# A change to a kernel

A Trainium2 kernel in Tile. Each change is traced through the code before it is run; then its result is given, and at the end why.

## The inputs

From the reference program:

~~~python
D_MODEL = 1024
BATCH = 1
SEQ = 1024
DEPTH = 1
DEC_BATCH = 1
DEC_SEQ = 32
PAST_LEN = 2048
CHUNK = 64
N_META = 16
D_CONV = 512
CONV_WIDTH = 31
N_HEADS = 8
N_KV_HEADS = 2
HEAD_DIM = 64
D_ATTN = N_HEADS * HEAD_DIM
D_KV = N_KV_HEADS * HEAD_DIM
WINDOW = 128
WIN_CHUNKS = WINDOW // CHUNK
N_BUCKETS = 32
MAX_DISTANCE = 256
D_FF = 2816
FFN_CONV_WIDTH = 3
D_IN = 2 * D_CONV + D_ATTN + 2 * D_KV
EPS = 1e-6
NEG_INF = -1e30
kernel_name = 'hymba_conformer_swa_sink_stream_step'
_drawn_inputs = setup_inputs
def setup_inputs(seed: int = 0) -> dict:
    key = jax.random.key(seed)
    ks = jax.random.split(key, 24)
    def nrm(k, shape, s):
        return jax.random.normal(k, shape, jnp.float32) * s
    win = min(WINDOW, PAST_LEN)
    return {
        'x_prompt': nrm(ks[0], (BATCH, SEQ, D_MODEL), 1.0),
        'x_sample': nrm(ks[1], (DEC_BATCH, DEC_SEQ, D_MODEL), 1.0),
        'cache_k_meta': nrm(ks[2], (DEPTH, DEC_BATCH, N_META, N_KV_HEADS, HEAD_DIM), 1.0),
        'cache_v_meta': nrm(ks[3], (DEPTH, DEC_BATCH, N_META, N_KV_HEADS, HEAD_DIM), 1.0),
        'cache_k_win': nrm(ks[4], (DEPTH, DEC_BATCH, win, N_KV_HEADS, HEAD_DIM), 1.0),
        'cache_v_win': nrm(ks[5], (DEPTH, DEC_BATCH, win, N_KV_HEADS, HEAD_DIM), 1.0),
        'state_conv_a': nrm(ks[6], (DEPTH, DEC_BATCH, CONV_WIDTH - 1, D_CONV), 0.5),
        'state_conv_ffn': nrm(ks[7], (DEPTH, DEC_BATCH, FFN_CONV_WIDTH - 1, D_FF), 0.5),
        'meta_tokens': nrm(ks[8], (N_META, D_MODEL), 1.0),
        'rel_bias_table': nrm(ks[9], (N_BUCKETS, N_HEADS), 0.5),
        'norm_mix': 1.0 + nrm(ks[10], (DEPTH, D_MODEL), 0.05),
        'w_in': nrm(ks[11], (DEPTH, D_MODEL, D_IN), D_MODEL ** -0.5),
        'conv_dw_w': nrm(ks[12], (DEPTH, CONV_WIDTH, D_CONV), CONV_WIDTH ** -0.5),
        'conv_dw_b': nrm(ks[13], (DEPTH, D_CONV), 0.01),
        'conv_ln_g': 1.0 + nrm(ks[14], (DEPTH, D_CONV), 0.05),
        'conv_ln_b': nrm(ks[15], (DEPTH, D_CONV), 0.01),
        'attn_sinks': nrm(ks[16], (DEPTH, N_HEADS), 1.0),
        'w_out': nrm(ks[17], (DEPTH, D_CONV + D_ATTN, D_MODEL), (D_CONV + D_ATTN) ** -0.5),
        'norm_ffn': 1.0 + nrm(ks[18], (DEPTH, D_MODEL), 0.05),
        'w_up': nrm(ks[19], (DEPTH, D_MODEL, 2 * D_FF), D_MODEL ** -0.5),
        'ffn_dw_w': nrm(ks[20], (DEPTH, FFN_CONV_WIDTH, D_FF), FFN_CONV_WIDTH ** -0.5),
        'ffn_dw_b': nrm(ks[21], (DEPTH, D_FF), 0.01),
        'w_down': nrm(ks[22], (DEPTH, D_FF, D_MODEL), D_FF ** -0.5),
        'norm_final': 1.0 + nrm(ks[23], (D_MODEL,), 0.05),
    }
def setup_inputs(seed=0):
    import zlib
    import numpy as np
    out = dict(_drawn_inputs(seed))
    spreads = {}
    factors = {'conv_dw_b': 6.566, 'conv_ln_b': 8.0, 'attn_sinks': 8.0, 'ffn_dw_b': 8.0}
    for name, (base, spread) in spreads.items():
        noise = np.random.default_rng([zlib.crc32(name.encode()), seed]).standard_normal(out[name].shape)
        drawn = base * np.exp(spread * noise) if base else spread * noise
        out[name] = jnp.asarray(drawn.astype(out[name].dtype))
    for name, factor in factors.items():
        out[name] = (out[name] * factor).astype(out[name].dtype)
    return out
~~~

## The kernel

This version passes the check below. Parts that the changes do not touch are left out, as marked.

~~~python
import math
from contextlib import nullcontext
import numpy as np
import concourse.bacc as bacc
import concourse.bass as bass
import concourse.tile as tile
from concourse import mybir
from concourse.bass_utils import run_bass_kernel_spmd
F32 = mybir.dt.float32
F32R = mybir.dt.float32r
AF = mybir.ActivationFunctionType
ALU = mybir.AluOpType
PSUM = bass.MemoryType.PSUM
DRAM = bass.MemoryType.DRAM
P = 128
D = 1024
KD = D // P
NMETA = 16
SEQ = 1024
NPR = NMETA + SEQ
NS = 32
T = NPR + NS
CHUNK = 64
# ... lines 24 to 27 left out
DFF = 2816
NF = DFF // P
GF = 2
NG = NF // GF
FW = 3
# ... lines 33 to 38 left out
H0 = NMETA - 4
OB = ((H0, 336 - H0), (336, 384), (720, 352))
# ... lines 41 to 44 left out
AW = (336 - H0, 384, ACCW - 720)
# ... lines 46 to 79 left out
AH = (1, 2, 1, 3, 5, 4, 5)
AG = (('00', '02'), ('h',), ('l',), ('10',), ('12',))
AT = (1, 8)
AT2 = 13
AFE = (0, 3, 18, 19)
GXW = FW - 1 + NPR + FW - 1 + NS
GOW = GXW - (FW - 1)
GS = NPR + FW - 1
MW = NMETA + 1
SEG = 3 * CHUNK
SCW = SEG + MW
KW = SEQ + MW * (-(-SEQ // SEG))
NPRE = 10
# ... lines 93 to 98 stand in the diff
SQB = ((1, 7), (2, 7), (2, 7))
SQD = ((0, 7), (2, 7), (2, 7))
RM = ((27, 31, 41), (45, 48, 53), (56, 59, 63))
VR = 16
BW = SEG + 2 * NMETA
SSW = 128 + NS + NMETA + 1
def _offsets(sizes):
    out, at = {}, 0
    for name, n in sizes:
        out[name] = (at, n)
        at += n
    return out, at
# ... lines 111 to 117 stand in the diff
        return nc.dram_tensor(name, shape, F32, kind="ExternalOutput").ap()
    xT = din("xT", P, KD, T)
    win = din("win", 14, P, KD, P)
    woa = din("woa", 8, P, 4, P)
    woc = din("woc", 8, P, 4, P)
    wup = din("wup", NF, 2, P, KD, P)
    wdn = din("wdn", KD, P, NF, P)
    prm = din("prm", P, NPRM)
    cst = din("cst", P, 4, P)
    oh = din("oh", NB, LINE)
    tab = din("tab", NB, 8)
    snk = din("snk", 8)
    g3r = din("g3r", D)
# ... lines 131 to 134 left out
    yT = dout("yT", P, KD, T - NMETA)
# ... lines 136 to 144 left out
    cfo = dout("cfo", P, NF, 4)
    with tile.TileContext(nc, schedule_with_timeline_sim=True) as tc:
        with tc.tile_pool(name="cons", bufs=1) as cp, tc.tile_pool(name="wp", bufs=2) as wp, \
                tc.tile_pool(name="xp", bufs=1) as xp, tc.tile_pool(name="dr", bufs=1, space=DRAM) as dp:
            body(nc, tc, cp, wp, xp, dp, locals())
    return nc
def body(nc, tc, cp, wp, xp, dp, io):
# ... lines 152 to 155 left out
    def pool(name, side):
        cm = tc.tile_pool(name=name, bufs=1, side=side, reuse_waits="tile")
# ... lines 158 to 160 left out
    def new(pl, name, *shape, dt=F32):
        return pl.tile([P, *shape], dt, tag=name, name=name)
# ... lines 163 to 166 left out
    stout = cp.tile([P, NF, 4], F32, tag="stout", name="stout")
    def pcol(name, i):
        o, _ = PRM[name]
# ... lines 170 to 177 left out
    rbt = new(xp, "rb", T)
# ... lines 179 to 181 left out
    for z, name, b in ((HI, "hi", 0), (HI, "hi", 2), (LO, "lo", 2), (HI, "hi", 1), (LO, "lo", 1), (LO, "lo", 0)):
        z[b] = new(ph, f"{name}{b}", KD, TB[b][1], dt=F32R)
    cC, pc = pool("acc", "left")
    acc = new(pc, "acc", NCV, ACCW)
    cG, pg = pool("glu", "left")
    glu = new(pg, "glu", NCV, EXTW)
    def flat(v):
        return v.rearrange("p a b -> p (a b)")
    def wload(src, dma_lo=False, dst=None):
        raw = wp.tile([P, 1024], F32, tag="raw", name="raw")
        nc.sync.dma_start(raw, src)
        hi, lo = dst or (wp.tile([P, 1024], F32R, tag="whi", name="whi"),
                         wp.tile([P, 1024], F32R, tag="wlo", name="wlo"))
        nc.scalar.copy(hi, raw)
        if dma_lo:
            nc.scalar.activation(lo, raw, AF.Copy, scale=-1.0)
            nc.gpsimd.dma_start(lo, raw, accum_op=ALU.add)
        else:
            nc.vector.tensor_tensor(out=lo, in0=raw, in1=hi.bitcast(F32), op=ALU.subtract)
        return hi, lo
    def wraw(src):
        raw = wp.tile([P, 1024], F32, tag="raw", name="raw")
        nc.sync.dma_start(raw, src)
        return raw
    def wsplit(raw, dst=None, dve=False):
        hi, lo = dst or (wp.tile([P, 1024], F32R, tag="whi", name="whi"),
                         wp.tile([P, 1024], F32R, tag="wlo", name="wlo"))
        nc.scalar.copy(hi, raw)
        if dve:
            nc.vector.tensor_tensor(out=lo, in0=raw, in1=hi.bitcast(F32), op=ALU.subtract)
        else:
            nc.scalar.activation(lo, raw, AF.Copy, scale=-1.0)
            nc.gpsimd.dma_start(lo, raw, accum_op=ALU.add)
        return hi, lo
    def split(hi, lo, src):
        nc.scalar.copy(hi, src)
        nc.vector.tensor_tensor(out=lo, in0=src, in1=hi.bitcast(F32), op=ALU.subtract)
    def mm3(ps, ks, whi, wlo, xhi, xlo, first=True, last=True):
# ... lines 220 to 224 left out
    def rms_steps(sums, c, div, R, root=False):
        parts = sums if isinstance(sums, list) else [sums]
        n = parts[0].shape[-1]
        subs = list(range(0, n - P, P)) + [n - P]
        ns = len(subs)
        fold = root and ns < 3
        ss = R[:, 400:400 + ns]
        v, t, r = (stat[:, c + ns * i:c + ns * i + ns] for i in range(3))
        if root:
            r = rootr[:, :ns]
        for i, at in enumerate(subs):
            for j, z in enumerate(parts):
                nc.tensor.matmul(ss[:, i:i + 1], z[:, at:at + P], ones[:, 0:1], start=j == 0, stop=j == len(parts) - 1)
        if root:
            nc.scalar.activation(r, ss, AF.Sqrt, scale=1.0 / div, bias=eps)
        nc.vector.tensor_scalar(out=v, in0=ss, scalar1=1.0 / div, scalar2=EPS, op0=ALU.mult, op1=ALU.add)
        if root:
            nc.vector.reciprocal(r, r)
        else:
            nc.gpsimd.tensor_tensor(out=r, in0=v, in1=mhalf[:, :ns], op=ALU.pow)
        nc.vector.scalar_tensor_tensor(out=t, in0=r, scalar=-0.5, in1=r, op0=ALU.mult, op1=ALU.mult)
        nc.vector.tensor_tensor(out=t, in0=t, in1=v, op=ALU.mult)
        if not fold:
            nc.vector.scalar_tensor_tensor(out=r, in0=t, scalar=1.5, in1=r, op0=ALU.add, op1=ALU.mult)
# ... lines 249 to 256 left out
        for i, at in enumerate(subs):
# ... lines 258 to 266 left out
        nc.scalar.activation(hi, x, AF.Copy, scale=g)
        nc.vector.scalar_tensor_tensor(out=lo, in0=x, scalar=g, in1=hi.bitcast(F32), op0=ALU.mult, op1=ALU.subtract)
    diag = [cp.tile([P, P], F32, tag=f"diag{i}", name=f"diag{i}") for i in range(4)]
    cPS = tc.tile_pool(name="psA", bufs=1, space=PSUM, reuse_waits="tile")
    pa = cPS.__enter__()
    spots = []
    def mmt():
        if spots:
            return pa.tile([P, 512], F32, tag=spots[-1], name=spots.pop())
        return pa.tile([P, 512], F32, tag="mm", name="mm", bufs=3)
# ... lines 277 to 283 left out
    for b, (t0, n) in enumerate(TB):
        if b == 0:
            pre = [[wp.tile([P, 1024], F32 if t == "raw" else F32R, tag=t, name=t) for t in ("raw", "whi", "wlo")]
                   for c in range(2)]
        for k in range(0, KD, 2):
            if b == 0 and k % 4 == 0:
                for c in range(2):
                    raw, hi, lo = (z[:, k * P:k * P + 512] for z in pre[c])
# ... lines 292 to 294 left out
        if b == 0:
            pre = [z[1:] for z in pre]
# ... lines 297 to 306 left out
        for _ in range(2):
# ... lines 308 to 363 left out
    def chain_taps(n):
        for _ in range(n):
# ... lines 366 to 369 left out
            at = T - (a1 - a0)
# ... lines 371 to 385 left out
        with tc.high_priority(offset=-1000000):
# ... lines 387 to 400 left out
    def bias_setup():
# ... lines 402 to 408 left out
        line = pa.tile([P, 512], F32, tag="s2", name="line", bufs=2)
# ... lines 410 to 416 left out
        t2 = acc[:, 2, 0:4 * BW]
# ... lines 418 to 422 left out
        t3 = acc[:, 3, :]
# ... lines 424 to 457 left out
        for i in range(3):
            at = i * CHUNK + NMETA
# ... lines 460 to 483 left out
    slot = [0]
# ... lines 485 to 487 left out
        ps = mmt()[:, :n]
# ... lines 489 to 498 left out
    def in_evac(c, b, ps):
# ... lines 500 to 530 left out
        else:
# ... lines 532 to 538 left out
            at = 0
            if b == 0:
                qput(qm[:, q, H0:], H0, NMETA)
                at = NMETA
# ... lines 543 to 564 left out
        while pend and pend[0][1] in ready:
# ... lines 566 to 572 left out
        for ps in in_mm(b, w, lead(c, b)):
# ... lines 574 to 587 left out
    def v_rows():
# ... lines 589 to 592 left out
        for dst, off, cs in ((va, 0, [[0]] + [range(i, min(i + 4, NCH)) for i in range(1, NCH, 4)]),
                             (vb, 128, [[1]] + [range(i, min(i + 4, NCH)) for i in range(2, NCH, 4)])):
            for cc in cs:
                vt = pa.tile([P, 512], F32, tag="s2", name="vt", bufs=2)
                for i, c in enumerate(cc):
                    at, n = window(c)
# ... lines 599 to 608 left out
        for ps in zip(*(in_mm(b, pre[c]) for c, b in step)):
# ... lines 610 to 618 left out
    raws = []
# ... lines 620 to 622 left out
    def take(dst=None, dve=False):
# ... lines 624 to 641 left out
    for _ in bias_steps:
        pass
    for _ in vr:
# ... lines 645 to 651 left out
    for f in (SEQ - 128, SEQ - 64):
        at = f + MW * (f // SEG + 1)
# ... lines 654 to 826 left out
    def after_glu():
# ... lines 828 to 835 left out
        for step in AG:
            for op in step:
                if op == "h":
                    raw = raws.pop(0)
                    hi, lo = (wp.tile([P, 1024], F32R, tag=t, name=t) for t in ("whi", "wlo"))
# ... lines 841 to 855 left out
    def ah_mm(m2, i, b):
        hi, lo = woav[m2][i]
        ps = mmt()[:, :OB[b][1]]
# ... lines 859 to 883 left out
    for _ in range(PF):
# ... lines 885 to 902 left out
        for _ in range(min(FILL[i], left)):
# ... lines 904 to 921 left out
    for _ in later:
        pass
    for _ in ahs:
# ... lines 925 to 927 left out
    def ln(b):
# ... lines 929 to 943 left out
        for p in range(1, NCV):
            nc.vector.tensor_tensor(out=zs[0], in0=zs[0], in1=zs[p], op=ALU.add)
        yield LNW[2]
        rms = rms_steps(zs[0], 27 + (b % 2) * 9, DCONV, mu)
        next(rms)
        squared.append(b)
        yield LNW[3]
        next(rms)
        yield LNW[4]
        R = next(rms)
        for p in range(NCV):
            nc.vector.tensor_tensor(out=a[p], in0=a[p], in1=R, op=ALU.mult)
        yield LNW[5]
        for p in range(NCV):
            nc.scalar.activation(a[p], a[p], AF.Silu, scale=pcol("lg", p), bias=pcol("lb", p))
        yield LNW[6]
        while not CVH:
            yield 1
        for p in range(NCV):
            with tc.high_priority(offset=-1000000) if b else nullcontext():
                for lo_, hi_, o in pieces(b, 0, SOFF, OB):
                    split(CVH[b][:, p, lo_:hi_], CVL[b][:, p, lo_:hi_], acc[:, p, o:o + hi_ - lo_])
# ... lines 966 to 969 left out
    ticks, begun, due = [0], [], []
    def tick():
        ticks[0] += 1
        for b, g in enumerate(lns):
            if len(due) == b:
                if ticks[0] < LN0 or begun and ticks[0] < begun[-1] + LNS or any(t[0] <= b for t in tapq):
                    return
                begun.append(ticks[0])
                due.append(ticks[0])
            if ticks[0] >= due[b]:
                due[b] = ticks[0] + next(g, 1000)
    whl, wres, squared, CVH, CVL = {}, [], [], [], []
    def open_cv():
# ... lines 983 to 985 left out
        for b, (t0, n) in enumerate(OB):
            CVH.append(new(pd, f"cvh{b}", 4, n, dt=F32R))
            CVL.append(new(pd, f"cvl{b}", 4, n, dt=F32R))
        for m in range(2):
            wres.append((new(pd, f"wrh{m}", 1024, dt=F32R), new(pd, f"wrl{m}", 1024, dt=F32R)))
    groups = [(m2, i, b) for m2 in range(2) for b in (1, 2) for i in range(2)]
    groups += [(2, i, b) for i in range(2) for b in range(3)] + [(3, i, b) for b in range(3) for i in range(2)]
    for g, (m2, i, b) in enumerate(groups):
        if m2 not in woav:
            woav[m2] = halves(woas.pop(0))
        for k, ps in enumerate(ah_mm(m2, i, b)):
# ... lines 997 to 1008 left out
    if not CVH:
        taps(1e9)
        while len(squared) < 3:
# ... lines 1012 to 1018 left out
    BH = new(ph, "bh", KD, T - H0, dt=F32R)
    BL = new(ph, "bl", KD, T - H0, dt=F32R)
    rbg = new(ph, "rbg", GXW)
    nc.gpsimd.memset(rbg[:, GS:GS + 2], 1.0)
    xd = dp.tile([P, KD, T - H0], F32, tag="xd", name="xd")
    yd = dp.tile([NF, P, T], F32, tag="yd", name="yd")
    yq = dp.tile([2, P, 7, 2, 4, DN], F32, tag="yq", name="yq")
    def conv_half(b, rms):
        t0, n = OB[b]
        at = t0 - H0
        for i, m in enumerate(2 * h + j for h in WOC for j in range(2)):
            hi, lo = whl[m // 2][m % 2]
            ps = mmt()[:, :n]
            for k in range(4):
                mm3(ps, [k], lambda k: hi[:, k, :], lambda k: lo[:, k, :], lambda k: CVH[b][:, k, :],
                    lambda k: CVL[b][:, k, :], k == 0, k == 3)
                tick()
            nc.vector.tensor_tensor(out=X[b][:, m, :], in0=X[b][:, m, :], in1=ps, op=ALU.add)
            sq_sum(X[b][:, m, :], rb[b][:, :n], acc[:, i % 4, t0:t0 + n], i, nc.gpsimd)
            gsplit(BH[:, m, at:at + n], BL[:, m, at:at + n], X[b][:, m, :], pcol("g2", m))
            if i % 2:
                nc.sync.dma_start(xd[:, m - 1:m + 1, at:at + n], X[b][:, m - 1:m + 1, :])
            if rms and i in RS:
                next(rms)
        for _ in rms or ():
            pass
    def rms2(b, pl, tag):
        R = pl.tile([P, 512], F32, tag=tag, name="R", bufs=2)
        rms = rms_steps(rb[b][:, :OB[b][1]], (b % 2) * 9, D, R)
        for _ in range(2):
            next(rms)
            yield
        z = next(rms)
        for lo_, hi_, o in pieces(b, FW - 1, GS, OB):
            nc.scalar.copy(rbg[:, o:o + hi_ - lo_], z[:, lo_:hi_])
        yield
    for b in range(3):
        for _ in lns[b]:
# ... lines 1057 to 1059 left out
    close(cG)
    close(cC)
    cT, pt_ = pool("t", "left")
    THI = [new(pt_, f"th{p}", 3, 4, n, dt=F32R) for p, n in enumerate(PNS)]
    TLO = [new(pt_, f"tl{p}", 3, 4, n, dt=F32R) for p, n in enumerate(PNS)]
    gx0 = new(pt_, "gx0", GXW)
    cR, pr = pool("tr", "left")
    traw = [new(pr, f"traw{i}", 3 * PNS[0]) for i in range(3)]
    hraw = [new(pr, f"hraw{i}", PNS[0]) for i in range(2)]
    t4s = [rbt[:, 0:4 * PNS[0]], new(pr, "t4", 4 * PNS[1])]
    close(cPS)
    with tc.tile_pool(name="psB", bufs=1, space=PSUM, reuse_waits="tile") as pf:
        def mmt():
# ... lines 1073 to 1079 stand in the diff
        free = []
        def hilo(hi, lo, raw):
            nc.scalar.copy(hi, raw)
            nc.vector.tensor_tensor(out=lo, in0=raw, in1=hi.bitcast(F32), op=ALU.subtract)
        def kv(z):
            return z.rearrange("p (a b) -> p a b", b=P)
        def up_src(f, u):
            return d.wup[f, u].rearrange("p a b -> p (a b)")
        def up_srcs(f):
            return up_src(f, 0), up_src(f, 1)
        class Up:
            pass
        ups = {}
# ... lines 1093 to 1122 stand in the diff
                      6: (kv(h12)[:, 4:8], kv(l12)[:, 4:8]), 7: (kv(h34)[:, 0:4], kv(l34)[:, 0:4]),
                      3: (kv(h34)[:, 4:8], kv(l34)[:, 4:8])}
            yield
        def form(q, p, n, e=0):
            a = PAT[p] - H0 + (q in (3, 4)) * PNS[p]
            if q < 5:
                k = 4 * (q in (2, 3))
                return BH[:, k:k + 4, a - e:a + n], BL[:, k:k + 4, a - e:a + n]
            return THI[p][:, q - 5, :, :n], TLO[p][:, q - 5, :, :n]
        def product(ps, q, p, key, n, first, e):
            hi, lo = ups[key].prod[q]
            xh, xl = form(q, p, n, e)
            for j in range(4):
                for w, x, i in ((hi, xh, 0), (hi, xl, 1), (lo, xh, 2)):
                    nc.tensor.matmul(ps, w[:, j, :], x[:, j, :], start=first and j + i == 0, stop=j == 3 and i == 2,
                                     skip_group_check=True)
        def x_cols(k, a, n):
            out = []
            for b, (t0, w) in enumerate(OB):
                lo_, hi_ = max(a, t0), min(a + n, t0 + w)
                if lo_ < hi_:
                    out.append((lo_ - a, hi_ - a, X[b][:, k, lo_ - t0:hi_ - t0]))
            return out
        def t_stage(p):
            n = PNS[p]
            t4 = t4s[p][:, 0:4 * n].rearrange("p (a b) -> p a b", a=4)
            def less(out, k, a, z):
                for lo_, hi_, x in x_cols(k, a, n):
                    nc.vector.scalar_tensor_tensor(out=out[:, lo_:hi_], in0=x, scalar=pcol("g2", k), in1=z[:, lo_:hi_],
                                                   op0=ALU.mult, op1=ALU.subtract)
            late = None
            for j in range(4):
                h, tr = hraw[j % 2][:, :n], traw[j % 3][:, 0:3 * n].rearrange("p (a b) -> p a b", a=3)
                hi, lo = THI[p][:, :, j, :], TLO[p][:, :, j, :]
                for lo_, hi_, x in x_cols(j, PAT[p], n):
                    nc.scalar.activation(h[:, lo_:hi_], x, AF.Copy, scale=pcol("g2", j))
                less(tr[:, 0], j, PAT[p] + n, h)
                less(tr[:, 1], 4 + j, PAT[p] + n, tr[:, 0])
                nc.vector.tensor_tensor(out=tr[:, 2], in0=tr[:, 1], in1=h, op=ALU.subtract)
                less(t4[:, j], 4 + j, PAT[p], tr[:, 1])
                nc.scalar.copy(hi, tr)
                if late:
                    nc.vector.tensor_tensor(out=late[1], in0=late[2], in1=late[0].bitcast(F32), op=ALU.subtract)
                late = hi, lo, tr
                if j == 3:
                    nc.vector.tensor_tensor(out=lo, in0=tr, in1=hi.bitcast(F32), op=ALU.subtract)
                yield
        def t4_stage(p):
            n = PNS[p]
            b = PAT[p] - H0 + n
            hilo(BH[:, 0:4, b:b + n], BL[:, 0:4, b:b + n], t4s[p][:, 0:4 * n].rearrange("p (a b) -> p a b", a=4))
# ... lines 1174 to 1181 left out
        def gate_done(f):
            G, Tm, _ = rows_of(f)
            nc.vector.tensor_tensor(out=G[:, NMETA:], in0=G[:, NMETA:], in1=rbg[:, NMETA:], op=ALU.mult)
            nc.gpsimd.tensor_copy(stout[:, f, 0:2], G[:, NPR:NPR + 2])
            nc.gpsimd.tensor_copy(stout[:, f, 2:4], G[:, GXW - 2:GXW])
            nc.vector.tensor_scalar(out=Tm[:, NMETA:], in0=G[:, NMETA:GOW], scalar1=pcol("fw", f * FW),
                                    scalar2=pcol("fb", f), op0=ALU.mult, op1=ALU.add)
            for k in range(1, FW):
                nc.vector.scalar_tensor_tensor(out=Tm[:, NMETA:], in0=G[:, NMETA + k:k + GOW],
                                               scalar=pcol("fw", f * FW + k), in1=Tm[:, NMETA:],
                                               op0=ALU.mult, op1=ALU.add)
            nc.scalar.activation(Tm[:, NMETA:], Tm[:, NMETA:], AF.Silu)
            nc.vector.tensor_tensor(out=Tm[:, NMETA:], in0=Tm[:, NMETA:], in1=rbg[:, NMETA + FW - 1:], op=ALU.mult)
        def y_done(f):
            G, Tm, Y = rows_of(f)
            tt_ = nc.vector.tensor_tensor
            tt_(out=Y[:, NMETA:NPR], in0=Y[:, NMETA:NPR], in1=Tm[:, NMETA:NPR], op=ALU.mult)
            gated[0] = tt_(out=Y[:, NPR:T], in0=Y[:, NPR:T], in1=Tm[:, GS:GOW], op=ALU.mult).ins
            if not 2 <= f < 18:
                nc.sync.dma_start(yd[f][:, NMETA:T], Y[:, NMETA:T])
                return
            c, i = divmod((f - 2) // 2, 4)
            def halves_of(z):
                z = z[:, NMETA:T].rearrange("p (a b c) -> p b a c", b=2, c=DN)
                return z[:, 0], z[:, 1]
            def put(q, z):
                nc.sync.dma_start(yq[c, :, q - 1, :, i, :], z)
            def form_row(z, at=0):
                return z[:, at:at + 2 * DN].rearrange("p (a c) -> p a c", c=DN)
            if f % 2 == 0:
                b11, b12 = halves_of(Y)
                t1 = form_row(Tm)
                tt_(out=t1, in0=b12, in1=b11, op=ALU.subtract)
                put(1, b11)
                put(5, t1)
                return
# ... lines 1218 to 1224 stand in the diff
            for q, z in ((6, t2), (2, b21), (7, t3), (3, b22), (4, t4)):
                put(q, z)
        SEQ_, SEQL = (1, 5, 6, 2, 7, 3, 4), (1, 6, 7, 5, 3, 2, 4)
        FIRST = (1, 5, 2)
        BANK = {1: 0, 6: 0, 7: 0, 4: 0, 5: 1, 3: 1, 2: 2}
        OUT = {1: (0, 0), 2: (0, 0), 5: (1, 1), 6: (0, 1), 7: (1, 1), 3: (0, 1), 4: (1, 0)}
        def up_dst(f):
            G, _, Y = rows_of(f)
            def dst(row, blk, p):
                n = PNS[p]
                a = PAT[p] + blk * n
                if row:
                    return [(0, n, Y[:, a:a + n])]
                e = 0 if blk else HALO[p]
                return [(lo_, hi_, G[:, o:o + hi_ - lo_]) for lo_, hi_, o in g_pieces(a - e, n + e)]
            return dst
# ... lines 1241 to 1249 stand in the diff
                    banks[k] = mmt()[:, :ns[p] + e]
                ps = banks[k][:, banks[k].shape[-1] - ns[p] - e:]
                product(ps, q, p, key, ns[p], q in FIRST, e)
                copy = fresh and (OUT[q], p) not in begun
                begun.add((OUT[q], p))
                for lo_, hi_, z in dst(*OUT[q], p):
                    if copy:
                        nc.scalar.copy(z, ps[:, lo_:hi_])
# ... lines 1258 to 1267 stand in the diff
        region = tc.manual_schedule(engines={mybir.EngineType.PE})
        region.__enter__()
        last_rms = rms2(2, pf, "nm")
        def group(f, u, p, c, mid=None):
            e = 0 if u or c else HALO[p]
            n = PNS[p] + e
            a = PAT[p] + c * PNS[p] - e
            ps = mmt()[:, :n]
            hi, lo = ups[f, u]
            for k in range(KD):
                if mid and k == KD // 2:
                    mid()
                mm3(ps, [k], lambda k: hi[:, k, :], lambda k: lo[:, k, :], lambda k: BH[:, k, a - H0:a - H0 + n],
                    lambda k: BL[:, k, a - H0:a - H0 + n], k == 0, k == KD - 1)
            G, _, Y = rows_of(f)
            if u:
                nc.scalar.copy(Y[:, a:a + n], ps)
            else:
                for lo_, hi_, o in g_pieces(a, n):
                    nc.scalar.copy(G[:, o:o + hi_ - lo_], ps[:, lo_:hi_])
# ... lines 1288 to 1292 left out
        def rms_step():
            with tc.high_priority():
                next(last_rms)
        for i in range(4):
# ... lines 1297 to 1299 left out
            next(t0s)
        w_plain(1, 0, *plain[:2])
        for i in range(4):
            group(0, 1, i // 2, i % 2)
            if i == 0:
                with tc.high_priority():
                    next(last_rms)
                gate_done(0)
            if i == 1:
                next(t1s)
        w_plain(1, 1, *plain[2:])
        next(t1s)
        y_done(0)
        gate_start(1)
        for i, (u, p, c) in enumerate(((0, 1, 0), (0, 1, 1), (0, 0, 0), (1, 1, 0), (1, 1, 1), (0, 0, 1), (1, 0, 0), (1, 0, 1))):
            group(1, u, p, c)
            if i in (0, 2):
                next(t1s)
            if i == 4:
                t4_stage(1)
                close(cR)
# ... lines 1321 to 1326 stand in the diff
                next(forms)
            if i > 4:
                next(forms)
            if i == 5:
                gate_done(1)
        t4_stage(0)
        for _ in forms:
            pass
        y_done(1)
        ny = T - NMETA
        def row(q, p):
            a = (q - 5) * 4 * PNS[p]
            return [flat(z[p].rearrange("p a b c -> p (a b) c"))[:, a:a + ny] for z in (THI, TLO)]
        arow = row(7, 0), row(7, 1)
        crow = row(5, 0), row(5, 1), row(6, 0), row(6, 1)
        late = [rbt[:, 0:ny], gx0[:, 0:ny], rbg[:, 0:ny]]
        class Feed:
# ... lines 1344 to 1346 left out
            def fill(self):
                while self.jobs and self.stages:
                    dst, src, view = self.jobs.pop(0)
                    z = self.stages.pop(0)
                    raw = view(z)
                    nc.sync.dma_start(raw, src)
                    self.ready.append((dst, raw, z))
            def take(self, keep=True):
                dst, raw, z = self.ready.pop(0)
                hilo(*dst, raw)
# ... lines 1357 to 1359 left out
        def f_job(c, q, p):
            return (form(q, p, DN), yq[c, :, q - 1, p], lambda z: z[:, 0:4 * DN].rearrange("p (a b) -> p a b", b=DN))
        def y_job(dst, f, a=0, n=T - NMETA):
            return [z[:, a:a + n] for z in dst], yd[f][:, NMETA + a:NMETA + a + n], lambda z: z[:, 0:n]
        def w_job(dst, i, k, f0, f1):
            return (dst, d.wdn[i * k:i * k + k, :, f0:f1, :].rearrange("m p a b -> p m (a b)"),
# ... lines 1366 to 1370 left out
        def fraw():
            return wp.tile([P, 1024], F32, tag="raw", name="raw")
        def d_mm(ps, w, rows, t0, n):
            at = t0 - NMETA
            mm3(ps, range(len(rows)), lambda k: w[0][:, k * P:k * P + P], lambda k: w[1][:, k * P:k * P + P],
                lambda k: rows[k][0][:, at:at + n], lambda k: rows[k][1][:, at:at + n])
        pairs = [(q, p) for q in SEQ_ for p in range(2)]
        def dn_forms(c, mp):
            src = [d.wdn[2 * mp + i, :, 8 * c + 2:8 * c + 10, :].rearrange("p a b -> p (a b)") for i in range(2)]
            g, u = fraw(), fraw()
            return w_forms(("d", c, mp), src, (g, u[:, 0:512], u[:, 512:]))
        def run(gen, forms, hook=None, at=(1, 3, 5, 7, 9, 11, 13)):
            for i, (q, p) in enumerate(gen):
                for _ in range(at.count(i) if forms else 0):
                    next(forms, None)
                if hook:
                    hook(q, p)
# ... lines 1388 to 1395 stand in the diff
        feeda = Feed([y_job(arow[0], 0), w_job(wa[1], 1, 4, 0, 2), y_job(arow[1], 1, 0, ny // 2),
                      y_job(arow[1], 1, ny // 2, ny // 2)], [x1a, x1b, x1c, x2c])
        feed = Feed([f_job(0, q, p) for q in (1, 6, 5, 2, 4) for p in range(2)], [])
        first = []
        def first_hook(q, p):
            if q == 7:
                if p == 0:
                    feeda.take(keep=False)
                    feeda.jobs.append(w_job(wa[0], 0, 4, 0, 2))
                    feeda.stages.append(x1a)
                    feeda.ready.append(feeda.ready.pop(0))
                    feeda.fill()
                else:
                    feeda.take(keep=False)
                    feeda.take(keep=False)
            if q == 5 and p:
                first.append(dn_forms(*STEPS[0]))
                next(first[0])
            if q == 3:
                if p:
# ... lines 1416 to 1426 stand in the diff
            for _ in range(TAKES.get(i, 0)):
                with tc.issue_after(copied if i > 9 else summed[0]) if i > 9 or i == 0 else nullcontext():
                    feed.take(keep=i >= 9)
                if i == 3:
                    feed.stages += late
                    feed.fill()
            t0, n = YB[b]
            ps = mmt()[:, :n]
            d_mm(ps, [z[:, m % 4] for z in wa[m // 4]], arow, t0, n)
            copied = nc.scalar.copy(X[b][:, m, t0 - OB[b][0]:], ps).ins
            if i % 2 and i > 5:
                with tc.issue_after(gated[0]):
                    next(first[0], None)
        feed = Feed([f_job(0, q, p) for q in (7, 3) for p in range(2)], late)
        for _ in range(4):
            feed.take()
        def xd_add(mp):
            for b, (t0, n) in enumerate(YB):
                z = nc.gpsimd.dma_start(X[b][:, 2 * mp:2 * mp + 2, t0 - OB[b][0]:],
                                        xd[:, 2 * mp:2 * mp + 2, t0 - H0:t0 - H0 + n], accum_op=ALU.add)
            return z.ins
        wend = []
        def wend_job(i):
            hi, lo = (free.pop(0).rearrange("p (a b) -> p a b", a=2) for _ in range(2))
            wend.append((hi, lo))
            return w_job((hi, lo), i, 2, 18, 22)
# ... lines 1453 to 1459 left out
        for i, (c, mp) in enumerate(STEPS):
            hook = None
            if i == 3:
                feed = Feed([f_job(1, q, p) for q, p in pairs], late)
                hook = lambda q, p: feed.take()
            elif i == 7:
                feed = Feed([y_job(crow[k], 18 + k) for k in range(4)], late)
                wfeed = Feed([], [fraw(), fraw()])
                hook = last_hook
            run(strassen(("d", c, mp), pairs, dn_dst(mp), (DN, DN), fresh=False),
                dn_forms(*STEPS[i + 1]) if i < 7 else None, hook)
# ... lines 1471 to 1477 left out
        def final(pos, parts):
            t0, n = ENDS[pos]
            rms = rms_steps(parts, (pos % 2) * 12, D, pf.tile([P, 512], F32, tag="nm", name="R", bufs=2), True)
            for _ in range(2):
                next(rms)
                yield
            R = next(rms)
            yield
            w = 2
            for k in range(KD):
                for lo_, hi_, x in x_cols(k, t0, n):
                    nc.vector.scalar_tensor_tensor(out=x, in0=x, scalar=pcol("g3", k), in1=R[:, lo_:hi_],
                                                   op0=ALU.mult, op1=ALU.mult)
                if (k + 1) % w == 0:
                    for lo_, hi_, x in x_cols(slice(k + 1 - w, k + 1), t0, n):
                        nc.sync.dma_start(d.yT[:, k + 1 - w:k + 1, t0 - NMETA + lo_:t0 - NMETA + hi_], x)
# ... lines 1494 to 1499 left out
        def turned(i, m):
            nc.scalar.copy(xts[i][:, (m - 3) * P:(m + 1) * P], tbank[0])
        def turn(i, m, out=True):
            if m % 4 == 0:
                tbank[0] = mmt()
            at = NMETA + i * P - H0
            nc.tensor.transpose(tbank[0][:, m % 4 * P:m % 4 * P + P], X[0][:, m, at:at + P], ident)
# ... lines 1507 to 1511 left out
        for pos, (t0, n) in enumerate(ENDS):
            scrs = [z[:, i:i + n] for z in (rbg, gx0)[:2 - pos] for i in range(0, GXW - n + 1, n)]
            last = pos + 1 == len(ENDS)
            for m in range(KD):
                ps = mmt()[:, :n]
                d_mm(ps, [z[:, m % 2] for z in wend[m // 2]], crow, t0, n)
                if pos and FS <= m < FS + 3:
                    next(fin, None)
# ... lines 1520 to 1522 left out
                for lo_, hi_, x in x_cols(m, t0, n):
                    nc.vector.tensor_tensor(out=x, in0=x, in1=ps[:, lo_:hi_], op=ALU.add)
                    nc.scalar.activation(to[:, lo_:hi_], x, AF.Square)
                if 0 < m < KD - last:
                    nc.gpsimd.tensor_tensor(out=parts[0], in0=parts[0], in1=to, op=ALU.add)
                elif m:
# ... lines 1529 to 1531 left out
                if pos and m >= FS + 3:
                    next(fin, None)
            for _ in fin or ():
                pass
            fin = final(pos, parts)
        def settle(t):
            yt, ts = yts[t], stat[:, 27 + 9 * t:36 + 9 * t]
            v, r, w, u = ts[:, 6:7], ts[:, 7:8], ts[:, 8:9], ts[:, 4:5]
            nc.scalar.activation(r, ts[:, 3:4], AF.Sqrt, scale=1.0 / D, bias=ts[:, 5:6])
            nc.vector.scalar_tensor_tensor(out=v, in0=ts[:, 3:4], scalar=1.0 / D, in1=ts[:, 5:6], op0=ALU.mult,
                                           op1=ALU.add)
# ... lines 1543 to 1545 left out
            nc.vector.tensor_scalar(out=u, in0=w, scalar1=r, scalar2=1.5, op0=ALU.mult, op1=ALU.add)
            if t + 1 < NTOK:
                nc.vector.tensor_tensor(out=r, in0=r, in1=u, op=ALU.mult)
                yield
                nc.scalar.activation(yt, yt, AF.Copy, scale=r)
                nc.sync.dma_start(d.yk[t], yt)
            else:
                nc.scalar.activation(yt[:, SPL:], yt[:, SPL:], AF.Copy, scale=r)
# ... lines 1554 to 1560 left out
        for t in range(NTOK):
            at = t * P
            xt, yt, ts = xts[t], yts[t], stat[:, 27 + 9 * t:36 + 9 * t]
            for i in range(4):
                ps = mmt()[:, :2 * P].rearrange("p (a b) -> p a b", a=2)
                for k in range(4):
                    xh, xl = (z[:, at:at + P] for z in crow[k])
# ... lines 1568 to 1598 left out
        for _ in done:
            pass
        for _ in fin:
# ... lines 1602 to 1682 left out
~~~

## The check

Each version is built for the chip and then run in the instruction-level simulator with its race detector on. The run must end, and the outputs must be finite and agree with the reference within bounds. A version can fail by a data race, a semaphore race, a deadlock, NaN or inf, wrong values, a read of memory that it has not written, or a refusal by the build. The simulator fills memory that was never written with NaN and refuses most reads of bytes that still belong to an earlier tile. Tile gives a tile its slot at its first write; tiles of one tag take their slots in the order in which the code first writes them, while other ready work may be reordered; a deadlock over slots is found when the kernel is built.

## Change 1, to the kernel above

~~~diff
--- before.py
+++ after.py
@@ -93,6 +93,11 @@
 PNS = (264, 264)
 PAT = (NMETA, NMETA + 2 * 264)
 HALO = (NMETA - H0, 0)
+L2F, L2E = 4, NF
+L2N = PNS[0] + HALO[0]
+XAT = {2: ((1, 0), (2, 0), (2, 1), (4, 0)), 3: ((1, 0), (1, 1), (2, 1))}
+L2SEQ = (1, 5, 6, 2, 3, 7, 4)
+L2AT = {"even": (1, 3, 5, 8, 10, 14, 16), "odd": (1, 3, 4, 5, 6, 7, 8, 9, 10, 11), "in": (2, 4, 5, 8, 9, 10, 11, 12, 12, 13)}
 DN = 264
 FORD = (0, 1, *range(2, 10, 2), *range(3, 10, 2), *range(10, 18, 2), *range(11, 18, 2), 18, 19, 20, 21)
 NSUM = 1
@@ -111,7 +116,7 @@
 PRM, NPRM = _offsets([("g1", KD), ("g2", KD), ("g3", KD), ("cw", NCV * CW), ("cb", NCV), ("lg", NCV),
                       ("lb", NCV), ("fw", NF * FW), ("fb", NF), ("fst", NF * (FW - 1))])
 def build():
-    nc = bacc.Bacc("TRN2", target_bir_lowering=False, num_devices=1)
+    nc = bacc.Bacc("TRN2", target_bir_lowering=False, num_devices=1, dynamic_dma_scratch_size=4096)
     def din(name, *shape):
         return nc.dram_tensor(name, shape, F32, kind="ExternalInput").ap()
     def dout(name, *shape):
@@ -1073,7 +1078,7 @@
             return pf.tile([P, 512], F32, tag="mm", name="mm", bufs=6)
         xf = [flat(x) for x in X]
         rows0, rows1 = (gx0, xf[0][:, 0:GOW], xf[0][:, GOW:GOW + T]), (xf[2][:, 0:GXW], xf[2][:, GXW:GXW + GOW], rbt)
-        raws = xf[1][:, 1056:2080], xf[2][:, 2150:2662], xf[1][:, 2112:2624]
+        raws = xf[1][:, 1072:2096], xf[2][:, 2150:2662], xf[1][:, 2112:2624]
         fst = prm[:, PRM["fst"][0]:PRM["fst"][0] + NF * 2].rearrange("p (a b) -> p a b", a=NF)
         def rows_of(f):
             return rows1 if f > 1 and f % 2 == 0 else rows0
@@ -1093,30 +1098,72 @@
         def w_plain(f, u, hi, lo):
             hilo(hi, lo, wraw(up_src(f, u)))
             ups[f, u] = kv(hi), kv(lo)
+        def w_part(hi, lo, raw):
+            nc.scalar.copy(hi, raw)
+            nc.scalar.activation(lo, raw, AF.Copy, scale=-1.0)
+            nc.gpsimd.dma_start(lo, raw, accum_op=ALU.add)
+        l2q, l2r, l2s = (xf[1][:, i:i + n] for i, n in ((0, 512), (512, 512), (2624, 256)))
+        l2w = []
+        def w_level2(g):
+            while len(l2w) < 3:
+                l2w.append(free.pop(0))
+            tt_ = nc.vector.tensor_tensor
+            z = l2w[2]
+            hilo(z[:, 0:512], z[:, 512:1024], g)
+            tt_(out=l2q[:, 0:256], in0=g[:, 0:256], in1=l2r[:, 0:256], op=ALU.subtract)
+            tt_(out=l2r[:, 0:256], in0=l2r[:, 0:256], in1=l2r[:, 256:512], op=ALU.add)
+            tt_(out=l2q[:, 256:512], in0=l2r[:, 0:256], in1=g[:, 0:256], op=ALU.subtract)
+            tt_(out=l2s, in0=g[:, 256:512], in1=l2q[:, 256:512], op=ALU.subtract)
         def w_forms(key, src, raws):
             w = ups[key] = Up()
             g, a, b = raws
             A, B = slice(0, 512), slice(512, 1024)
             for z, y in ((b, src[1][:, B]), (a, src[1][:, A]), (g, src[0])):
                 nc.sync.dma_start(z, y)
+            if isinstance(key, int) and key % 2 == 0 and L2F <= key < L2E:
+                nc.sync.dma_start(l2r, up_src(key + 1, 0)[:, B])
             yield
-            a22, hg, lg, h12, l12, h34, l34 = (free.pop(0) for _ in range(7))
+            two = isinstance(key, int) and L2F <= key < L2E
+            if key == L2F:
+                free[:] = [free[i] for i in (0, 1, 3, 4, 5, 6, 7, 8, 2, 9)]
+            a22, hg, lg, h12, l12, h34, l34 = (None if two and i == 2 else free.pop(0) for i in range(7))
             tt_ = nc.vector.tensor_tensor
             hilo(a22[:, A], a22[:, B], b)
             tt_(out=b, in0=a, in1=b, op=ALU.add)
             tt_(out=a, in0=g[:, A], in1=a, op=ALU.subtract)
             yield
-            hilo(hg, lg, g)
+            if two:
+                w_part(hg[:, A], hg[:, B], g[:, A])
+            else:
+                hilo(hg, lg, g)
             yield
+            if two and key % 2 == 0:
+                w_level2(g[:, B])
+                yield
             hilo(h12[:, A], l12[:, A], b)
             tt_(out=b, in0=b, in1=g[:, A], op=ALU.subtract)
             yield
             hilo(h12[:, B], l12[:, B], b)
             tt_(out=g[:, B], in0=g[:, B], in1=b, op=ALU.subtract)
             yield
+            if two and key % 2 == 0:
+                for z, raw in zip(l2w, (l2r, l2q)):
+                    (hilo if key == L2F else w_part)(z[:, A], z[:, B], raw)
+                    yield
             hilo(h34[:, A], l34[:, A], a)
             yield
             hilo(h34[:, B], l34[:, B], g[:, B])
+            if two:
+                if key == NF - 1:
+                    free[:] = l2w + free + [hg, h34, l34, a22]
+                else:
+                    free.extend((hg, h12, l12, h34, l34, a22))
+                k, h = kv(hg), kv(a22)
+                h12, l12, h34, l34 = (kv(z) for z in (h12, l12, h34, l34))
+                w.prod = {1: (k[:, 0:4], k[:, 4:8]), 4: (h[:, 0:4], h[:, 4:8]), 5: (h12[:, 0:4], l12[:, 0:4]),
+                          6: (h12[:, 4:8], l12[:, 4:8]), 7: (h34[:, 0:4], l34[:, 0:4]), 3: (h34[:, 4:8], l34[:, 4:8])}
+                yield
+                return
             free.extend((h34, l34, hg, lg, a22) if key == NF - 1 else (h12, l12, hg, lg, h34, l34, a22))
             w.prod = {1: (kv(hg)[:, 0:4], kv(lg)[:, 0:4]), 2: (kv(hg)[:, 4:8], kv(lg)[:, 4:8]),
                       4: (kv(a22)[:, 0:4], kv(a22)[:, 4:8]), 5: (kv(h12)[:, 0:4], kv(l12)[:, 0:4]),
@@ -1218,7 +1265,7 @@
             _, Te, Ye = rows_of(f - 1)
             b12, t1 = halves_of(Ye)[1], form_row(Te)
             b21, b22 = halves_of(Y)
-            t2, t4, t3 = form_row(G), form_row(G, 2 * DN), form_row(Tm)
+            t2, t4, t3 = form_row(xf[1]), form_row(xf[1], 2 * DN), form_row(Tm)
             tt_(out=t3, in0=b22, in1=b12, op=ALU.subtract)
             tt_(out=t2, in0=b22, in1=t1, op=ALU.subtract)
             tt_(out=t4, in0=b21, in1=t2, op=ALU.subtract)
@@ -1241,9 +1288,13 @@
         def dn_dst(mp):
             return lambda row, blk, p: x_cols(2 * mp + row, NMETA + (2 * p + blk) * DN, DN)
         summed, gated = [None], [None]
-        def strassen(key, steps, dst, ns, halo=(0, 0), fresh=True):
-            banks, begun = {}, set()
+        def strassen(key, steps, dst, ns, halo=(0, 0), fresh=True, pre=(), inner=None):
+            banks, begun = {}, set(pre)
             for q, p in steps:
+                if q == "L":
+                    next(inner)
+                    yield q, p
+                    continue
                 k = p, BANK[q]
                 e = halo[p] if q in (1, 2) else 0
                 if q in FIRST:
@@ -1258,10 +1309,77 @@
                     else:
                         summed[0] = nc.vector.tensor_tensor(out=z, in0=z, in1=ps[:, lo_:hi_], op=ALU.add).ins
                 yield q, p
+        def l2_blocks(Z, k):
+            return Z[:, k, 0:4 * PNS[0]].bitcast(F32).rearrange("p (b n) -> p b n", b=2)[:, :, 0:L2N]
+        def x_level2():
+            w = L2N
+            st = xf[1][:, 0:4 * w].rearrange("p (k b n) -> p k b n", k=2, b=2)
+            b11, b12, b21, b22 = st[:, 0, 0], st[:, 0, 1], st[:, 1, 0], st[:, 1, 1]
+            tt_ = nc.vector.tensor_tensor
+            e = HALO[0]
+            for r in range(2):
+                for i in range(2):
+                    nc.sync.dma_start(st[:, i], l2_blocks(BH, 4 + r + 2 * i))
+                    nc.gpsimd.dma_start(st[:, i], l2_blocks(BL, 4 + r + 2 * i), accum_op=ALU.add)
+                yield
+                h = b12[:, 0:e]
+                tt_(out=h, in0=h, in1=b22[:, 0:e], op=ALU.add)
+                tt_(out=h, in0=h, in1=b21[:, 0:e], op=ALU.subtract)
+                tt_(out=h, in0=h, in1=b11[:, 0:e], op=ALU.add)
+                tt_(out=b12, in0=b12, in1=b11, op=ALU.subtract)
+                tt_(out=b22, in0=b22, in1=b12, op=ALU.subtract)
+                tt_(out=b11, in0=b22, in1=b11, op=ALU.subtract)
+                w_part(XH[:, 0:2, r, :], XL[:, 0:2, r, :], st[:, 0])
+                w_part(XH[:, 2, r, :], XL[:, 2, r, :], b22)
+                yield
+                tt_(out=l2t[r], in0=b21, in1=b22, op=ALU.subtract)
+                yield
+            a = PAT[1] - H0
+            for r in range(2):
+                hilo(BH[:, 4 + r, a:a + PNS[1]], BL[:, 4 + r, a:a + PNS[1]], l2t[r][:, e:])
+            yield
+        l2t = xf[1][:, 2624:2624 + L2N], xf[0][:, GOW + T:GOW + T + L2N]
+        def level2(f):
+            a22, s32, a12 = (kv(z) for z in l2w)
+            w = {1: (a12[:, 0:2], a12[:, 4:6]), 2: (a12[:, 2:4], a12[:, 6:8]), 3: (a12[:, 0:2], a12[:, 4:6]),
+                 4: (a22[:, 2:4], a22[:, 6:8]), 5: (a22[:, 0:2], a22[:, 4:6]), 6: (s32[:, 2:4], s32[:, 6:8]),
+                 7: (s32[:, 0:2], s32[:, 4:6])}
+            at = 0, PAT[1] - H0 - HALO[0]
+            def xs(q):
+                if q < 5:
+                    k, a = 4 + 2 * (q in (2, 3)), at[q > 2]
+                    return [z[:, k:k + 2, a:a + L2N] for z in (BH, BL)]
+                return [z[:, {7: 0, 5: 1, 6: 2}[q]] for z in (XH, XL)]
+            banks = {}
+            dsts = up_dst(f), up_dst(f + 1)
+            for q in L2SEQ:
+                if q == 6:
+                    hilo(l2w[2][:, 0:256], l2w[2][:, 512:768], l2s)
+                if q == 2:
+                    banks[2] = pf.tile([P, 512], F32, tag="nm", name="R", bufs=2)
+                elif q in FIRST:
+                    banks[BANK[q]] = mmt()
+                ps = banks[BANK[q]][:, 0:L2N]
+                hi, lo = w[q]
+                xh, xl = xs(q)
+                for j in range(2):
+                    for z, x, i in ((hi, xh, 0), (hi, xl, 1), (lo, xh, 2)):
+                        nc.tensor.matmul(ps, z[:, j, :], x[:, j, :], start=q in FIRST and j + i == 0,
+                                         stop=j == 1 and i == 2, skip_group_check=True)
+                row, p = OUT[q]
+                ps = ps[:, L2N - PNS[p] - HALO[p]:]
+                for lo_, hi_, z in dsts[row](0, 0, p):
+                    if q in (4, 5):
+                        nc.scalar.copy(z, ps[:, lo_:hi_])
+                    else:
+                        nc.vector.tensor_tensor(out=z, in0=z, in1=ps[:, lo_:hi_], op=ALU.add)
+                yield
         def up_strassen(f, steps):
             gate_start(f)
-            for q, p in strassen(f, steps, up_dst(f), PNS, HALO):
-                if (q, p) == (3 if f < NF - 1 else 2, 1):
+            two = L2F <= f < L2E
+            pre = [((0, 0), p) for p in range(2)] if two and f % 2 else ()
+            for q, p in strassen(f, steps, up_dst(f), PNS, HALO, True, pre, level2(f) if two and not f % 2 else None):
+                if (q, p) == (3, 1):
                     gate_done(f)
                 yield q, p
             y_done(f)
@@ -1321,6 +1439,7 @@
                 cR, pr = pool("sl", "left")
                 sl = new(pr, "sl", 4 * (T - NMETA), dt=F32R)
                 sl = [sl[:, i * 1024:i * 1024 + 1024] for i in range(4)]
+                XH, XL = (new(pr, z, 3, 2, L2N, dt=F32R) for z in ("xh", "xl"))
                 rawr = [wp.tile([P, 1024], F32R, tag="raw", name="rawr") for _ in range(2)]
                 free += sl[:3] + rawr + sl[3:] + plain
                 forms = w_forms(2, up_srcs(2), raws)
@@ -1388,8 +1507,26 @@
             for _ in forms or ():
                 pass
         STEPS = [(c, mp) for c in range(2) for mp in (3, 2, 1, 0)]
+        even = [z for z in pairs if z[0] != 2]
+        for i in (4, 6, 8, 10, 12, 14, 16):
+            even.insert(i, ("L", 0))
+        even[16], even[17] = even[17], even[16]
+        odd = [z for z in pairs if z[0] != 2]
+        forms2 = x_level2()
         for f in range(2, NF - 1):
-            run(up_strassen(f, pairs), w_forms(f + 1, up_srcs(f + 1), raws))
+            kind = "even" if f % 2 == 0 else "odd"
+            steps = even if f % 2 == 0 else odd
+            hook = None
+            if not L2F <= f < L2E:
+                steps = pairs
+            if f < L2F:
+                hook = lambda q, p: next(forms2, None) if (q, p) in XAT[f] else None
+            at = (1, 3, 5, 7, 9, 11, 13)
+            if f + 1 == L2F:
+                at = L2AT["in"]
+            elif L2F <= f < L2E:
+                at = L2AT[kind]
+            run(up_strassen(f, steps), w_forms(f + 1, up_srcs(f + 1), raws), hook, at)
         wa = [form(3, p, 2 * P) for p in range(2)]
         x1a, x1b, x1c, x2a, x2b, x2c = (z[:, i:i + n] for z, i, n in (
             (xf[1], 0, ny), (xf[1], ny, ny), (xf[1], 2 * ny, ny // 2), (xf[2], 0, ny), (xf[2], ny, ny), (xf[2], 2150, ny // 2)))
@@ -1416,11 +1553,11 @@
                     feeda.take(keep=False)
                     feed.stages += [x1b, x2b, rbt]
                     feed.fill()
-            if q == 2 and p:
+            if q == 4 and not p:
                 feeda.take(keep=False)
                 feed.stages += [x1a, x2a]
                 feed.fill()
-        run(up_strassen(NF - 1, [(q, p) for q in SEQL for p in range(2)]), None, first_hook)
+        run(up_strassen(NF - 1, [(q, p) for q in SEQL if q != 2 for p in range(2)]), None, first_hook)
         TAKES = {0: 2, 1: 1, 3: 1, 4: 1, 12: 1, 15: 1, 17: 1, 19: 1, 21: 1}
         for i, (m, b) in enumerate([(m, b) for m in range(KD - 1, -1, -1) for b in (1, 2)] +
                                    [(m, 0) for m in range(KD - 1, -1, -1)]):
~~~

### Trace

1. Hunks in order.
 - Constants: `L2F, L2E = 4, 22`, `L2N = 268`, and the trip tables `XAT`, `L2SEQ`, `L2AT`.
 - `dynamic_dma_scratch_size=4096`.
 - `raws[0]` moves to `xf[1][1072:2096]`.
 - New `w_part`, `w_level2`; `l2q`, `l2r`, `l2s` in `xf[1]` at 0, 512, 2624; `w_forms` pops six pieces for f>=4 and reorders `free`.
 - `y_done`: t2 and t4 move from G to `xf[1][0:1056]`.
 - `strassen` gains `pre`, `inner` and "L" steps; new `x_level2`, `level2`; `gate_done` moves to (3,1) for f=21.
 - `XH`, `XL` join pool `sl`; new run loop; `first_hook` takes at (4,0) instead of (2,1).

2. Algebra of weights. `w_level2` receives A12(f)=[a11|a12], and `l2r` holds A12(f+1)=[a21|a22]. It forms `l2q[0:256]`=a11-a21 (S3), `l2r[0:256]`=a21+a22 (S1), `l2q[256:512]`=S1-a11 (S2) and `l2s`=a12-S2 (S4). `zip(l2w,(l2r,l2q))` puts [S1|a22] in l2w[0] and [S3|S2] in l2w[1]. The `w` table takes a22 for 4, S1 for 5, S2 for 6 and S3 for 7. S4 overwrites a11 at q=6, after product 1 and before product 3. `g[:, B]` is still original, since its subtraction comes after `w_level2`.

3. Algebra of columns. `l2_blocks` views 0:1056 as two runs of 528 and keeps 268 of each: columns 0:268 (p=0 with halo) and 528:796. The code makes T1=b12-b11, T2=b22-T1, T3=T2-b11 and T4=b21-T2. XH order is T3, T1, T2, matching `{7: 0, 5: 1, 6: 2}`. Product 4 reads BH[4:6, 528:796], yet T4 is written only to 532:796. Are the four halo columns wrong for C21? They still hold the original b12. The first four columns were changed to b12+b22-b21+b11; with that value T4=b21-b22+b12'-b11, which equals the original b12. The halo closes exactly.

4. BH overwrite. The last `x_level2` part replaces B21 of p=1 in k=4,5. `XAT` gives four trips in f=2 and three in f=3; the generator has 3+3+1 yields, so the write comes at (2,1) of f=3, after product (2,1). Later q=2 steps are filtered out; q=3 for p=1 reads from 796 and q=3 for p=0 reads 268:532. Neither meets 532:796.

5. Scratch in `xf[1]` (3072 columns).
 - `st` is 0:1072, and g now starts at 1072. The r=1 DMA comes at (4,0) of f=2 and its last reads at (1,0) and (1,1) of f=3. `l2r` is loaded at i=2 of f=3, after them.
 - `y_done(2)` is even and returns before touching `xf[1]`.
 - `l2t[0]` at 2624:2892 is read at i=7 of f=3; `l2s` is written at i=8.
 - `l2t[1]` is `xf[0][2146:2414]`, inside 8*324=2592.
 - `y_done(odd)` overwrites 0:1056. Could forms still be pending? An even key at or above 4 has ten yields; `"odd"` and `"in"` each hold ten entries, ending at 11 and 13, the last trips. All `l2r`/`l2q` reads precede it.

6. Free list. Start: [s0,s1,s2,r0,r1,s3,p0,p1,p2,p3], taking `plain` as four pieces from its slices. Key 2 gives h12,l12=r0,r1; key 3 the same, leaving [s3,p0,s0,r0,r1,p2,p3,s1,s2,p1]. The reorder at key 4 gives [s3,p0,r0,r1,p2,p3,s1,s2,s0,p1]. Six pops make a22=s3, hg=p0, h12,l12=r0,r1 and h34,l34=p2,p3; l2w=s1,s2,s0. In f=3, s1 and s2 are h34,l34, last read at i=11. They are overwritten at i=11 (after that product) and i=12. Closed.

7. Middle trips. Key 5 inside f=4: hg at 5 (read 0,1), h12 A at 8 (read 2,3), h12 B at 10 (read 5,7), h34 A at 14 (read 9,11), h34 B at 16 (read 13,15). Key 6 inside f=5: hg 4, level2 5, h12 6 and 7, l2w 8 and 9, h34 10 and 11; every half was read earlier. At key 21 r0 and r1 are still h12,l12 and stay out of `free`. `fraw()` takes tag "raw" at (5,1), after products 6 and 5 in SEQL, so no old raw piece is read later. The list again has 3+1+4=8 entries.

8. Level-2 destinations. Even steps put L at 4,6,8,10,12,14,17. Row f gets products 1,6,2,3 by step 12, before `gate_done(f)` at step 15, and adds to blocks that q=1 copied at steps 0,1. Row f+1 gets q=5 by copy, q=7 by add and q=4 by copy; then f+1 has `pre` for (0,0) and adds. Its G is gx0, last used by f-1; t2 and t4 left G for this reason. `gate_start(f+1)` runs after these writes and its body is left out; a sane role, filling columns GS:GS+2, would not overlap.

9. PSUM. Level 1 holds four mm banks in an even trip and level 2 adds two, making six of `bufs=6`; product 2 uses "nm". Each group starts in its own bank with `start` on its first matmul only, so the Trainium skill's PSUM page warning about `first_mm` clearing another group's bits is not met. The next trip's first bank waits only on earlier evacuations, so no cycle appears.

10. Last trip. For f=21 the order is 1,6,7,5,3,4. wa[1] (BH from 796) is taken at (3,1), and wa[0] at (4,0) after both q=3 products; q=4 reads k=0:4. `y_done(21)` returns before t2/t4, so x1a is safe, and `l2s` was read in f=20.

11. Legality. `w_part` uses a ScalarE copy and a Pool accumulate DMA. The Trainium skill's DMA page ties accumulate and cast to SWDGE, which is gpsimd here. BH and BL are bitcast to F32 before their DMAs. Each new accumulate covers at most 128*2 rows, a small descriptor count for the reduced scratch; other Pool DMAs may be in left-out lines.

12. Space in bytes. XH and XL are 2*6432=12864, against 12288 released: net growth 576. Terms, some assumed: wp 24576, X 33920, BH/BL 67840, rbg 4304, TH/TL 50688, gx0 4304, sl 16896, XH/XL 12864, stout 352, prm 1168, diag 2048, rbt 4288. That is 223248, before `stat` and small constants, against 229376-4096=225280. The slack is 2032. If all of `cst` (2048) stays resident it is exceeded by 16; its tile is in left-out lines, so the sum does not decide.

13. Weighing: every printed ordering, index and sum closes. The riskiest new access is product 4's read of BH at 528:532, closed by the three `h` operations. The remaining doubts are the tight space and the reduced descriptor scratch, neither shown to fail. The forecast is a pass.

Verdict before the run: it passes the check (chance of passing: 79 in 100).

### Result

The version passed the check. It also gave the right result on a Trainium2 chip.

## Why change 1 passed

A near version deadlocked:

~~~text
DeadlockException: Deadlock detected!
Tile raw_8789 (needed by I-8793, InstDMACopy from kernel.py::1123) is waiting for a slot of tag 'raw' (without tag= or offset=, a tile's tag is its name) of pool 'wp' (bufs=2); all of that tag's slots are held by raw_8790, rawr_4148.
If the tiles on a line above must be live at the same time, raise bufs= for their tag or give some of them another tag.
  line 1806, in kernel: r = run_bass_kernel_spmd(build(), [ins], core_ids=[0]).results[0]
  line 152, in build: with tile.TileContext(nc, schedule_with_timeline_sim=True) as tc:
~~~

From that version to this one (the hunks that bear on the fault; 7 others are left out):

~~~diff
--- before.py
+++ after.py
@@ -94,10 +94,9 @@
 PAT = (NMETA, NMETA + 2 * 264)
 HALO = (NMETA - H0, 0)
-L2F, L2E = 4, 20
+L2F, L2E = 4, NF
 L2N = PNS[0] + HALO[0]
 XAT = {2: ((1, 0), (2, 0), (2, 1), (4, 0)), 3: ((1, 0), (1, 1), (2, 1))}
 L2SEQ = (1, 5, 6, 2, 3, 7, 4)
-L2AT = {"even": (1, 3, 5, 8, 10, 14, 16), "odd": (1, 3, 4, 5, 6, 7, 8, 9, 10, 11), "in": (1, 3, 5, 8, 9, 10, 11, 12, 12, 13),
-        "out": (1, 3, 5, 6, 7, 9, 10)}
+L2AT = {"even": (1, 3, 5, 8, 10, 14, 16), "odd": (1, 3, 4, 5, 6, 7, 8, 9, 10, 11), "in": (2, 4, 5, 8, 9, 10, 11, 12, 12, 13)}
 DN = 264
 FORD = (0, 1, *range(2, 10, 2), *range(3, 10, 2), *range(10, 18, 2), *range(11, 18, 2), 18, 19, 20, 21)
@@ -1126,6 +1125,6 @@
             yield
             two = isinstance(key, int) and L2F <= key < L2E
-            if key == L2E:
-                free[:] = l2w + free[2:4] + [free[1], free[0]] + free[4:]
+            if key == L2F:
+                free[:] = [free[i] for i in (0, 1, 3, 4, 5, 6, 7, 8, 2, 9)]
             a22, hg, lg, h12, l12, h34, l34 = (None if two and i == 2 else free.pop(0) for i in range(7))
             tt_ = nc.vector.tensor_tensor
@@ -1149,13 +1148,15 @@
             yield
             if two and key % 2 == 0:
-                w_part(l2w[0][:, A], l2w[0][:, B], l2r)
-                yield
-                w_part(l2w[1][:, A], l2w[1][:, B], l2q)
-                yield
+                for z, raw in zip(l2w, (l2r, l2q)):
+                    (hilo if key == L2F else w_part)(z[:, A], z[:, B], raw)
+                    yield
             hilo(h34[:, A], l34[:, A], a)
             yield
             hilo(h34[:, B], l34[:, B], g[:, B])
             if two:
-                free.extend((hg, h12, l12, h34, l34, a22))
+                if key == NF - 1:
+                    free[:] = l2w + free + [hg, h34, l34, a22]
+                else:
+                    free.extend((hg, h12, l12, h34, l34, a22))
                 k, h = kv(hg), kv(a22)
                 h12, l12, h34, l34 = (kv(z) for z in (h12, l12, h34, l34))
~~~

The easiest place to break was the hand-over of the two `rawr` pieces, r0 and r1. They fill both slots of tag 'raw', which `g, u = fraw(), fraw()` later needs. Both must stay out of `free` once product 5 of f=21 has run. The reorder under `key == L2F` makes them h12 and l12 for key 4. `free.extend((hg, h12, l12, h34, l34, a22))` keeps them there through key 21, and `free[:] = l2w + free + [hg, h34, l34, a22]` drops them.

In the near version, key 4 takes h12,l12,h34 = s0,r0,r1. At key 20 its `l2w + free[2:4] + ...` leaves r1 at the head of what remains, so key 21 gets a22 = r1 and l12 = r0. r1 is then read by product 4, the last in `SEQL`, and goes back to `free`. The load order b, a, g gives u (likely raw_8790) the slot of r0. g (likely raw_8789) then waits on rawr_4148, likely r1. This piece mapping is recomputed by hand. The rule, one slot per live tile and `bufs=2`, comes from the message.

The near version also loaded `l2r` at i=1, before the hook's last read of `st`. Its move to i=2 removes that hazard (not run).

The trace in hindsight. The forecast was right. Steps 6, 7 and 10 decided it: r0 and r1 remain h12,l12 through key 21, stay out of `free`, and `fraw()` comes after products 6 and 5. Recounted, the piece lists, the ten-entry trip tables, the L positions 4,6,8,10,12,14,17, the 3+3+1 yields and the 223248-byte sum all hold. Step 6 took `plain` partly from use, step 8 guessed the body of `gate_start`, and step 12 assumed which tiles are resident. The result settles that space, the 4096 scratch and the unseen `gate_start` do no harm here.

To carry over. When a kernel recycles weight pieces through a free list and some of them are tiles of a tag allocated again later, follow those pieces key by key to the last one. Check that none is still an operand or in the list when the new tiles of that tag are first written.
